# A change to a kernel

A Trainium2 kernel in Tile. Each change is traced through the code before it is run; then its result is given, and at the end why.

## The inputs

From the reference program:

~~~python
D_MODEL = 1024
BATCH = 1
SEQ = 256
DEPTH = 2
POOL_WINDOWS = (2, 4, 8, 16)
POOL_GROUPS = len(POOL_WINDOWS)
POOL_GROUP_DIM = D_MODEL // POOL_GROUPS
POOL_WIDTH = POOL_GROUPS * POOL_GROUP_DIM
ATTN_GROUPS = ((128, 1), (512, 4), (2048, 16))
HEADS_PER_GROUP = 4
N_HEADS = HEADS_PER_GROUP * len(ATTN_GROUPS)
HEAD_DIM = D_MODEL // 8
ATTN_WIDTH = N_HEADS * HEAD_DIM
ATTN_OUT = HEADS_PER_GROUP * HEAD_DIM
Q_BLOCK = 64
NEG_INF = -1e30
N_BUCKETS = 32
MAX_DISTANCE = 1024
D_FF = ((8 * D_MODEL // 3 + 255) // 256) * 256
CONV_WIDTH = 3
EPS = 1e-6
SPLITS = [int(s) for s in np.cumsum([POOL_WIDTH, ATTN_WIDTH, ATTN_WIDTH, ATTN_WIDTH, D_MODEL])]
IN_WIDTH = POOL_WIDTH + 3 * ATTN_WIDTH + 2 * D_MODEL
kernel_name = "hybrid_pool_dilated_attn_convffn_encoder"
_drawn_inputs = setup_inputs
def setup_inputs(seed: int = 0) -> dict:
    key = jax.random.key(seed)
    ks = jax.random.split(key, 16)
    f32 = jnp.float32
    def nrm(k, shape, scale):
        return jax.random.normal(k, shape, f32) * scale
    return {
        "x": nrm(ks[0], (BATCH, SEQ, D_MODEL), 1.0),
        "w_in": nrm(ks[1], (DEPTH, D_MODEL, IN_WIDTH), D_MODEL ** -0.5),
        "w_pool": nrm(ks[2], (DEPTH, POOL_GROUPS, POOL_GROUP_DIM, POOL_GROUP_DIM), POOL_GROUP_DIM ** -0.5),
        "pool_scale": 1.0 + nrm(ks[3], (DEPTH, POOL_WIDTH), 0.02),
        "w_a": nrm(ks[4], (DEPTH, POOL_WIDTH, D_MODEL), POOL_WIDTH ** -0.5),
        "w_b": nrm(ks[5], (DEPTH, ATTN_OUT, D_MODEL), ATTN_OUT ** -0.5),
        "w_o": nrm(ks[6], (DEPTH, D_MODEL, D_MODEL), D_MODEL ** -0.5),
        "norm1": 1.0 + nrm(ks[7], (DEPTH, D_MODEL), 0.02),
        "norm2": 1.0 + nrm(ks[8], (DEPTH, D_MODEL), 0.02),
        "w_up": nrm(ks[9], (DEPTH, D_MODEL, 2 * D_FF), D_MODEL ** -0.5),
        "conv_w": nrm(ks[10], (DEPTH, CONV_WIDTH, D_FF), CONV_WIDTH ** -0.5),
        "conv_b": nrm(ks[11], (DEPTH, D_FF), 0.01),
        "w_down": nrm(ks[12], (DEPTH, D_FF, D_MODEL), D_FF ** -0.5),
        "rel_bias": nrm(ks[13], (N_BUCKETS, N_HEADS), 0.2),
        "norm_f": 1.0 + nrm(ks[14], (D_MODEL,), 0.02),
    }
def setup_inputs(seed=0):
    import zlib
    import numpy as np
    out = dict(_drawn_inputs(seed))
    spreads = {}
    factors = {'pool_scale': 4.464,
     'norm1': 3.899,
     'norm2': 2.82,
     'conv_b': 8.0,
     'rel_bias': 3.55,
     'norm_f': 2.887}
    for name, (base, spread) in spreads.items():
        noise = np.random.default_rng([zlib.crc32(name.encode()), seed]).standard_normal(out[name].shape)
        drawn = base * np.exp(spread * noise) if base else spread * noise
        out[name] = __import__('jax').numpy.asarray(drawn.astype(out[name].dtype))
    for name, factor in factors.items():
        out[name] = (out[name] * factor).astype(out[name].dtype)
    return out
~~~

## The kernel

This version passes the check below. Parts that the changes do not touch are left out, as marked.

~~~python
from contextlib import ExitStack
import numpy as np
import concourse.bass as bass
import concourse.tile as tile
from concourse import mybir
from concourse._compat import with_exitstack
from concourse.masks import make_identity
F32 = mybir.dt.float32
F32R = mybir.dt.float32r
AF = mybir.ActivationFunctionType
ALU = mybir.AluOpType
AX = mybir.AxisListType
P = 128
D = 1024
S = 256
DEPTH = 2
KD = D // P
HD = 128
HPG = 4
NG = 3
NH = HPG * NG
AW = NH * HD
DFF = 2816
NF = DFF // P
EPS = 1e-6
NEG = -(2.0**100)
WINDOWS = (2, 4, 8, 16)
PAD = 8
C_Q, C_K, C_V, C_GP, C_GA = 1024, 1024 + AW, 1024 + 2 * AW, 1024 + 3 * AW, 2048 + 3 * AW
NT = 5
WARM = (5, 1, 2, 1)
PAIRS = (2, 4, 0, 1, 3, 5)
LAG = 6
ENTRY = 4
HALVES = (slice(0, 512), slice(512, D))
SEGMENTS = (HALVES, (slice(0, 512), slice(512, 768), slice(768, D)))
def _buckets(rel):
    n = -rel
    ret = (n < 0).astype(np.int32) * 16
    n = np.abs(n)
    large = 8 + (np.log(np.maximum(n, 1) / 8) / np.log(1024 / 8) * 8).astype(np.int32)
    large = np.minimum(large, 15)
    return (ret + np.where(n < 8, n, large)).astype(np.int32)
# ... lines 44 to 56 left out
def _edge_table():
    rows = []
    for w in WINDOWS:
        h = w // 2
        left = [w / (i + h) for i in range(h)]
        right = [w / (S - i + h) for i in range(S - h + 1, S)]
        rows.append(left + right + [1.0] * (16 - w + 1))
    return np.asarray(rows, np.float32).reshape(1, 64)
class Weights:
    RAW, BUFS, LOOK = 3, 5, 3
    def __init__(self, tc, pool, idle):
        self.tc, self.nc, self.pool, self.idle = tc, tc.nc, pool, idle
        self.loads, self.pieces = [], []
        self.n_loaded, self.n_split, self.n_got = 0, 0, 0
        self.raw, self.split = {}, {}
        self.live = set()
        self.behind, self.n_behind = (), 0
        self.n_scaled, self.gains = 0, None
    def add(self, src, shape, cuts, tag=None):
        n = len(self.loads)
        self.loads.append((src, shape, tag))
        return [(n, cut, c_shape) for cut, c_shape in cuts]
    def use(self, pieces, slots=()):
        slots = list(slots) + [None] * len(pieces)
        self.pieces += [p + (slot,) for p, slot in zip(pieces, slots)]
    def load(self, upto):
        while self.n_loaded < min(upto, len(self.loads)):
            src, shape, tag = self.loads[self.n_loaded]
            name = f"raw{self.n_loaded}"
            if tag is None:
                t = self.pool.tile([P, *shape], F32, tag="raw", bufs=self.RAW, name=name)
            else:
                t = self.idle.tile([P, *shape], F32, tag=tag, name=name)
            self.nc.sync.dma_start(out=t, in_=src)
            self.raw[self.n_loaded] = t
            self.n_loaded += 1
    def load_by(self, n):
        src, shape, tag = self.loads[self.n_loaded]
        t = self.pool.tile([P, *shape], F32, tag="raw", bufs=self.RAW, name=f"raw{self.n_loaded}")
        self.raw[self.n_loaded] = t
        self.n_loaded += 1
        step = shape[0] // n
        for c in range(0, shape[0], step):
            self.nc.sync.dma_start(out=t[:, c : c + step], in_=src[:, c : c + step])
            yield
    def queue_behind(self, insts, n):
        self.behind, self.n_behind = insts, self.n_split + n
    def _split(self, upto):
        nc = self.nc
        first = self.n_split
# ... lines 107 to 122 left out
    def open_next(self):
        nc, i = self.nc, self.n_split
        n, cut, shape, slot = self.pieces[i]
        if slot is None:
            self.live.add(i)
            h, l = (
                self.pool.tile([P, *shape], F32R, tag=tag, bufs=self.BUFS, name=f"{tag}{i}")
                for tag in ("wh", "wl")
            )
        else:
            tag, part, of = (*slot, 0, 1)[:3]
            if part == 0:
                self.shared = self.idle.tile([P, of, 2, *shape], F32R, tag=tag, name=f"{tag}{i}")
# ... lines 136 to 144 left out
        def scaled(j):
            k = (i * shape[0] + j) % KD
            g = self.gains[:, k : k + 1]
            return (
                lambda: nc.scalar.activation(h[:, j], src[:, j], AF.Copy, scale=g),
                lambda: nc.vector.scalar_tensor_tensor(
                    out=l[:, j], in0=src[:, j], scalar=g, in1=h[:, j].bitcast(F32),
                    op0=ALU.mult, op1=ALU.subtract,
                ),
            )
        return [scaled(j) for j in range(shape[0])]
    def get(self, look=LOOK):
        i = self.n_got
        self.n_got += 1
        self._split(i + 1 + look)
        return i, self.split[i]
    def free(self, i):
        self.live.discard(i)
@with_exitstack
def encoder(ctx, tc, x, w_in, w_pool, pool_scale, w_a, w_b, w_o, norm1, norm2, w_up, conv_w,
            conv_b, w_down, rel_bias, norm_f, onehot, edges, out):
    nc = tc.nc
    const = ctx.enter_context(tc.tile_pool(name="const", bufs=1))
    wpool = ctx.enter_context(tc.tile_pool(name="weights", bufs=1))
    big = ctx.enter_context(tc.tile_pool(name="big", bufs=1))
    sm = ctx.enter_context(tc.tile_pool(name="small", bufs=2))
    acc = ctx.enter_context(tc.tile_pool(name="acc", bufs=4, space=bass.MemoryType.PSUM))
    mmp = ctx.enter_context(tc.tile_pool(name="mmp", bufs=4, space=bass.MemoryType.PSUM))
    dram = ctx.enter_context(tc.tile_pool(name="dram", bufs=1, space=bass.MemoryType.DRAM))
    W = Weights(tc, wpool, big)
    def cols(w, c0):
        src = w[:, c0 : c0 + 256].rearrange("(k p) c -> p k c", p=P)
        return W.add(
            src, (8, 256), [((lambda t, j=j: t[:, :, j * P : (j + 1) * P]), (8, P)) for j in (0, 1)]
        )
    def rows(w, r0, n=2, c0=0, width=1024, tag=None, pieces=2):
        src = w[r0 : r0 + n * P, c0 : c0 + width].rearrange("(k p) c -> p k c", p=P)
        h = n // pieces
        return W.add(
            src, (n, width), [((lambda t, j=j: t[:, j * h : (j + 1) * h, :]), (h, width)) for j in range(pieces)],
            tag,
        )
    for l in range(DEPTH):
        for g in range(NG):
            c0 = C_V + g * 512
            slots = (("m2", 0, 2), ("m2", 1, 2), ("ybig",), ("at2",)) if g == 0 else ()
            for j in range(2):
                tag = "k1" if l == 0 and g == 1 and j == 0 else None
                W.use(rows(w_in[l], j * 512, 4, c0, 512, tag), slots[2 * j : 2 * j + 2])
        if l == 0:
            W.n_scaled = len(W.pieces)
        for c in range(3, -1, -1):
            W.use(cols(w_in[l], c * 256))
# ... lines 198 to 221 left out
        for c in range(4):
            W.use(rows(w_o[l], c * 256))
        slots = (("v1",), ("ybig",), ("at2",))
        for j in range(2):
            W.use(rows(w_up[l], j * 512, 4, 0, 512), slots[2 * j : 2 * j + 2])
        for f in range(0, NF, 2):
            a = cols(w_up[l], f * P) if f >= ENTRY else []
            g = cols(w_up[l], DFF + f * P)
            W.use([a[0], g[0], a[1], g[1]] if a else g)
            if f >= LAG:
                W.use(rows(w_down[l], (f - LAG) * P))
        for f in range(NF - LAG, NF, 2):
            W.use(rows(w_down[l], f * P))
    h = const.tile([P, 2, D], F32, name="h")
    xv = x[0].rearrange("(m t) d -> m t d", t=2)
    def gain(src):
        g = sm.tile([P, D], F32, tag="gain", bufs=1, name="gain")
        nc.sync.dma_start(out=g, in_=src.partition_broadcast(P))
        return g
    ident = const.tile([P, P], F32, name="ident")
    mhalf = const.tile([P, 1], F32, name="mhalf")
    gcol = const.tile([P, KD], F32, name="gcol")
    def begin():
        rows8 = sm.tile([KD, P], F32, tag="gain", bufs=1, name="grows")
        nc.scalar.dma_start(out=rows8, in_=norm1[0].rearrange("(k p) -> k p", p=P))
        first, second = W.load_by(4), W.load_by(2)
        def part_of_x(t, n):
            nc.sync.dma_start(out=h[:, t, HALVES[n]], in_=xv[:, t, HALVES[n]])
        part_of_x(0, 0)
        next(first)
        part_of_x(1, 0)
        for _ in range(3):
            next(first)
        part_of_x(0, 1)
        part_of_x(1, 1)
# ... lines 257 to 259 left out
        ones = sm.tile([P, P], F32, tag="s", name="ones")
        nc.vector.memset(ones, 1.0)
        make_identity(nc, ident)
        nc.vector.memset(mhalf, -0.5)
        ps = mmp.tile([P, P], F32, tag="mm", name="gain_ps")
        warm(ps, ones, WARM[0])
        nc.tensor.transpose(ps[:, 0:KD], rows8, ident[:KD, :KD])
        nc.vector.tensor_copy(gcol, ps[:, 0:KD])
        ps = mmp.tile([P, P], F32, tag="mm", name="warm_ps")
        warm(ps, ones, WARM[1])
        return lambda n: warm(ps, ones, n)
    def warm(ps, a, n):
        for _ in range(n):
            nc.tensor.matmul(ps, a, a, start=True, stop=True)
    prm = const.tile([P, DEPTH, 96], F32, name="prm")
    hps = const.tile([P, DEPTH, 8], F32, name="hps")
    edge = const.tile([P, 4, 16], F32, name="edge")
    def load_params():
        nc.sync.dma_start(out=edge.rearrange("p a b -> p (a b)"), in_=edges[0].partition_broadcast(P))
        for l in range(DEPTH):
            rowst = sm.tile([96, P], F32, tag="s", name="prow")
            nc.sync.dma_start(out=rowst[0:66, :], in_=conv_w[l].rearrange("w (f p) -> (w f) p", p=P))
            nc.sync.dma_start(out=rowst[66:88, :], in_=conv_b[l].rearrange("(f p) -> f p", p=P))
            nc.sync.dma_start(out=rowst[88:96, :], in_=pool_scale[l].rearrange("(f p) -> f p", p=P))
            pt = mmp.tile([P, 512], F32, tag="mm", name="prm_ps")
            nc.tensor.transpose(pt[:, :96], rowst, ident[:96, :96])
            nc.vector.tensor_copy(prm[:, l, :], pt[:, :96])
            nc.vector.tensor_scalar_mul(hps[:, l, :], prm[:, l, 88:96], 0.5)
    bt = const.tile([P, HPG, NT * P], F32, name="bt")
    def load_bias():
        oh = big.tile([P, NT * 256], F32, tag="ybig", name="onehot_sb")
        nc.gpsimd.memset(oh, 0.0)
        rb = sm.tile([P, P], F32, tag="s", name="rb")
        nc.gpsimd.memset(rb, 0.0)
        for r in (0, 64):
            nc.sync.dma_start(out=oh[r : r + 33, :], in_=onehot)
            for g in range(NG):
                cc = slice(32 * g, 32 * g + HPG)
                nc.sync.dma_start(out=rb[r : r + 32, cc], in_=rel_bias[:, g * HPG : (g + 1) * HPG])
        for g in range(NG):
            nc.gpsimd.memset(rb[32:33, 32 * g : 32 * g + HPG], 1.0)
        rr = sm.tile([P, P], F32R, tag="ms", name="rr")
        nc.vector.tensor_copy(rr, rb)
        nc.vector.tensor_sub(
            out=rr[64:96], in0=rb[64:96], in1=rr[64:96].bitcast(F32)
        )
        ohr = big.tile([P, NT * 256], F32R, tag="m2", name="onehot_r")
        nc.scalar.copy(out=ohr, in_=oh)
        return rr, ohr
    def build_bias(rr, ohr):
        fsb = big.tile([96, NT * 256], F32, tag="q1", name="fsb")
        for c0, groups in ((0, (0, 0)), (512, (0, 1)), (1024, (2,))):
            width = 256 * len(groups)
            ps = acc.tile([P, 512], F32, tag="acc", name="f_ps")
            nc.tensor.matmul(ps[:, :width], rr, ohr[:, c0 : c0 + width], start=True, stop=True)
            for j, g in enumerate(groups):
                cc = slice(j * 256, (j + 1) * 256)
                rows = slice(32 * g, 32 * g + HPG)
                nc.vector.tensor_copy(fsb[rows, c0 + j * 256 : c0 + (j + 1) * 256], ps[rows, cc])
            yield
        n = HPG * NT * 256
        fd = dram.tile([1, n], F32, name="fd")
        fv = fd[0].rearrange("(h e) -> h e", h=HPG)
        for g, cc in enumerate((slice(0, 768), slice(768, 1024), slice(1024, 1280))):
            nc.sync.dma_start(out=fv[:, cc], in_=fsb[32 * g : 32 * g + HPG, cc])
        sk = dram.tile([P, n + 1], F32, name="sk")
        nc.sync.dma_start(out=sk[:, 0:n], in_=fd[0].partition_broadcast(P))
        for blk, kind in enumerate((2, 0, 1, 3, 4)):
            src = bass.AP(
                sk.tensor, sk.offset + kind * 256 + 127, [[n, P], [NT * 256, HPG], [1, P]]
            )
            nc.sync.dma_start(out=bt[:, :, blk * P : (blk + 1) * P], in_=src)
        yield
    def bias_of(t, hh):
        if t == 0:
            return bt[:, hh, P:].rearrange("p (a b) -> p a b", a=2)
        b = bt[:, hh, 0:256]
        (pstep, pn), _ = b.ap
        return bass.AP(b.tensor, b.offset, [[pstep, pn], [3 * P, 2], [1, 256]])
    class Norm:
        def __init__(self, fin, ahead=None):
            self.fin, self.ahead = fin, ahead
            self.xn = big.tile([P, 2, D], F32, tag="xn", name="xn")
            self.ss = [sm.tile([P, 4], F32, tag="ss", name="ss") for _ in range(2)]
        def add(self, t, n, cc, ps=None):
            ss = self.ss[t]
            if ps is not None:
                nc.vector.tensor_add(out=h[:, t, cc], in0=ps, in1=h[:, t, cc])
            junk = sm.tile([P, 512], F32, tag="s", name="junk")
            nc.scalar.activation(
                junk[:, 0 : cc.stop - cc.start], h[:, t, cc], AF.Square, scale=D**-0.5,
                accum_out=ss[:, n : n + 1],
            )
            if self.ahead is not None:
                nc.vector.tensor_mul(out=self.xn[:, t, cc], in0=h[:, t, cc], in1=self.ahead[:, cc])
            if n == 0:
                nc.gpsimd.tensor_scalar_add(ss[:, 3:4], ss[:, 0:1], EPS)
            else:
                nc.gpsimd.tensor_add(out=ss[:, 3:4], in0=ss[:, 3:4], in1=ss[:, n : n + 1])
            if cc.stop == D:
                r = sm.tile([P, 1], F32, tag="rstd", name="rstd")
# ... lines 361 to 363 left out
    def to_channels(x2, psum, g):
        tag = "acc" if psum is acc else "mm"
        def fin(t, r, xn):
            for n in range(4):
                cc = slice(n * 256, (n + 1) * 256)
                nc.vector.scalar_tensor_tensor(
                    out=xn[:, cc], in0=h[:, t, cc], scalar=r[:, 0:1], in1=g[:, cc],
                    op0=ALU.mult, op1=ALU.mult,
                )
            for n in range(2):
                pt = psum.tile([P, 4, P], F32, tag=tag, name="xt_ps")
                ks = slice(4 * n, 4 * n + 4)
                for k in range(4):
                    c0 = (4 * n + k) * P
                    nc.tensor.transpose(pt[:, k, :], xn[:, c0 : c0 + P], ident)
                oh, ol = (x2[:, ks, part, t, :] for part in (0, 1))
                last = [
                    nc.scalar.copy(out=oh, in_=pt),
                    nc.vector.tensor_sub(out=ol, in0=pt, in1=oh.bitcast(F32)),
                ]
                if n == 0:
                    yield
            if t == 1:
                W.queue_behind(last, 6)
        return fin
    def store(t, r, xn):
        ov = out[0].rearrange("(m t) d -> m t d", t=2)
        nc.vector.tensor_scalar_mul(xn[:, 0:512], xn[:, 0:512], r[:, 0:1])
        nc.sync.dma_start(out=ov[:, t, 0:512], in_=xn[:, 0:512])
        nc.scalar.mul(out=xn[:, 512:], in_=xn[:, 512:], mul=r[:, 0:1])
        nc.sync.dma_start(out=ov[:, t, 512:], in_=xn[:, 512:])
        yield
    def chunk_mm(ps, wh, wl, xh, xl, nk):
        for k in range(nk):
            nc.tensor.matmul(ps, wh(k), xh[:, k], start=(k == 0), stop=False)
            nc.tensor.matmul(ps, wh(k), xl[:, k], start=False, stop=False)
            nc.tensor.matmul(ps, wl(k), xh[:, k], start=False, stop=(k == nk - 1))
    def two_sums(ps, wh, wl, x2, nk):
        for k in range(nk):
            nc.tensor.matmul(ps, wh(k), x2[:, k], start=(k == 0), stop=False)
        for k in range(nk):
            nc.tensor.matmul(ps[:, 1], wl(k), x2[:, k, 0], start=False, stop=(k == nk - 1))
    def proj(x2):
        i, (wh, wl) = W.get()
        ps = mmp.tile([P, 2, S], F32, tag="mm", name="proj_ps")
        two_sums(ps, lambda k: wh[:, k, :], lambda k: wl[:, k, :], x2, KD)
        W.free(i)
        return ps[:, 0], ps[:, 1]
    def halves(a):
        return a.rearrange("p (t m) -> p t m", t=2)
    def in_order(a):
        return a.rearrange("p (m t) -> p t m", t=2)
    def add_up(out, sums):
        nc.scalar.copy(out=out, in_=sums[1])
        nc.vector.tensor_add(out=out, in0=sums[0], in1=out)
    def row_mm(ps, ah, al, wh, wl, first, last):
        nc.tensor.matmul(ps, ah, wh, start=first, stop=False)
        nc.tensor.matmul(ps, ah, wl, start=False, stop=False)
        nc.tensor.matmul(ps, al, wh, start=False, stop=last)
    def residual_mm(parts, n, done, hold=4, fill=None):
        ps = [[acc.tile([P, 512], F32, tag="acc", name="res_ps") for _ in range(2)] for _ in range(2)]
        def one(part, ps_, t, cc, start, stop):
            ah, al, wh, wl = part
            row_mm(ps_, ah[:, t], al[:, t], wh[:, 0, cc], wl[:, 0, cc], start, stop)
        held = []
        for k in range(n):
# ... lines 430 to 432 left out
            if k < n - hold:
                for t in range(2):
                    for c in range(2):
                        one(part, ps[t][c], t, slice(c * 512, c * 512 + 512), k == 0, False)
                W.free(i)
            else:
                held.append((i, part))
            yield
        then, half = None, None
        for t in range(2):
            for m, cc in enumerate(SEGMENTS[t]):
                c, c0 = divmod(cc.start, 512)
                res = ps[t][c][:, c0 : c0 + cc.stop - cc.start]
                if c0:
                    nc.vector.tensor_add(out=h[:, t, cc], in0=res, in1=h[:, t, cc])
                    res = mmp.tile([P, cc.stop - cc.start], F32, tag="mm", name="res2_ps")
                for j, (i, part) in enumerate(held):
                    one(part, res, t, cc, c0 != 0 and j == 0, j == hold - 1)
                if half:
                    run(half)
                    half = None
                if then and m:
                    half = then()
                    next(half)
                    then = None
                then = done(t, m, cc, res) or then
        if half:
            run(half)
        rest = fill() if fill else None
        half = then()
        next(half)
# ... lines 464 to 468 left out
    def run(gen):
        for _ in gen:
            pass
    def v_tile():
        return acc.tile([P, 512], F32, tag="acc", name="v_ps")
    def v_sum(ps, x2, t, n, piece):
        _, (wh, wl) = piece
        passes = [(0, wh, 0), (0, wl, 0), (1, wh, 0), (0, wh, 1), (0, wl, 1), (1, wh, 1)]
        for m, (part, w, j) in enumerate(passes):
            nc.tensor.matmul(
                ps, x2[:, 2 * n + j, part, t, :], w[:, j, :], start=(n + m == 0),
                stop=(n == 3 and m == 5),
            )
    def two_parts(tag, name):
        return big.tile([P, KD, 2, 2, P], F32R, tag=tag, name=name)
    def begin_values_of_x():
        more = begin()
        W.gains = gcol
        raw_x = [
            big.tile([P, KD, 2, P], F32R, tag=tag, name=name) for tag, name in (("xn", "xuh"), ("q1", "xul"))
        ]
        xuh, xul = raw_x
        ss = [sm.tile([P, 4], F32, tag="ss", name="ss") for _ in range(2)]
        rs = [sm.tile([P, 1], F32, tag="rstd", name="rstd") for _ in range(2)]
        def turn_x(t, c0, n=4):
            ks = slice(c0, c0 + n)
            pt = mmp.tile([P, n, P], F32, tag="mm", name="xt_ps")
            for k in range(n):
                nc.tensor.transpose(pt[:, k, :], h[:, t, (c0 + k) * P : (c0 + k + 1) * P], ident)
            def keep():
                nc.scalar.copy(out=xuh[:, ks, t, :], in_=pt)
                nc.vector.tensor_sub(out=xul[:, ks, t, :], in0=pt, in1=xuh[:, ks, t, :].bitcast(F32))
            return keep
        def square(t, n):
            cc = HALVES[n]
            junk = sm.tile([P, 512], F32, tag="p", bufs=3, name="junk")
            if n == 0:
                nc.scalar.activation(
                    junk, h[:, t, cc], AF.Square, scale=D**-0.5, accum_out=ss[t][:, n : n + 1]
                )
            else:
                nc.vector.scalar_tensor_tensor(
                    out=junk, in0=h[:, t, cc], scalar=1.0 / D, in1=h[:, t, cc],
                    op0=ALU.mult, op1=ALU.mult, accum_out=ss[t][:, n : n + 1],
                )
            if n == 0:
                nc.gpsimd.tensor_scalar_add(ss[t][:, 3:4], ss[t][:, 0:1], EPS)
            else:
                nc.gpsimd.tensor_add(out=ss[t][:, 3:4], in0=ss[t][:, 3:4], in1=ss[t][:, 1:2])
                return nc.gpsimd.tensor_tensor(out=rs[t], in0=ss[t][:, 3:4], in1=mhalf, op=ALU.pow)
        def whole(n, tag):
            ks = slice(4 * n, 4 * n + 4)
            f = big.tile([P, 4, 2, P], F32, tag=tag, name="xu")
            nc.vector.tensor_add(out=f, in0=xuh[:, ks].bitcast(F32), in1=xul[:, ks].bitcast(F32))
            return f
        ps = [v_tile() for _ in range(2)]
        chunks, pieces = {}, []
        def split(k):
            if k % 2 == 0:
                pieces.append(W.n_split)
                chunks[k], chunks[k + 1] = W.open_next()
            return chunks[k]
        def product(t, k, kind):
            wh, wl = W.split[pieces[k // 2]]
            a, w = {"hh": (xuh, wh), "lh": (xul, wh), "hl": (xuh, wl)}[kind]
            first = k == 0 and kind == "hh"
            last = k == KD - 1 and kind == ("lh" if t else "hl")
            return nc.tensor.matmul(ps[t], a[:, k, t, :], w[:, k % 2, :], start=first, stop=last)
        def both(k):
            hi, lo = split(k)
            hi()
            return lo()
        def products(*steps):
            for t, k, kinds in steps:
                for kind in kinds:
                    last = product(t, k, kind)
            return last
        keep = turn_x(0, 0, 2), turn_x(0, 2, 2)
        more(WARM[2])
        keep[0]()
        both(0)
        keep[1]()
        products((0, 0, ("hh", "lh")))
        keep = turn_x(1, 0)
        products((0, 0, ("hl",)))
        more(WARM[3])
        keep()
        both(1)
        products((1, 0, ("hh", "hl", "lh")), *((t, 1, ("hh", "lh", "hl")) for t in range(2)))
        both(2)
        products(*((t, 2, ("hh", "lh", "hl")) for t in range(2)))
        keep = turn_x(0, 4)
        both(3)
# ... lines 562 to 565 left out
        keep()
        products((0, 3, ("hh", "lh", "hl")))
        keep = turn_x(1, 4)
        both(4)
        keep()
        W.load(5)
        products((1, 3, ("hh", "lh", "hl")), (0, 4, ("hh", "lh", "hl")))
        both(5)
        pool = square(1, 1)
        products((1, 4, ("hh", "lh", "hl")), (0, 5, ("hh", "lh", "hl")))
        for k in range(6, KD):
            both(k)
            products((1, k - 1, ("hh", "lh", "hl")), (0, k, ("hh", "lh", "hl")))
        f1 = whole(1, "k0")
        pe = products((1, KD - 1, ("hh", "hl", "lh")))
        W.load(6)
        W.n_got = W.n_split
# ... lines 583 to 587 left out
    def first_values(rs, raw_x, fs, done, pe, keep_values):
        xuh, xul = raw_x
        x2 = two_parts("x", "x2")
        rows = mmp.tile([P, 2, P], F32, tag="mm", name="r_ps")
        with tc.issue_after(pe.ins):
            for t in range(2):
                nc.tensor.transpose(rows[:, t, :], rs[t][:, 0:1].to_broadcast([P, P]), ident)
        for k in range(0, KD, 2):
            f = fs[k // 4][:, k % 4 : k % 4 + 2]
# ... lines 597 to 601 left out
            oh, ol = (x2[:, k : k + 2, part] for part in (0, 1))
            nc.scalar.copy(out=oh, in_=f)
            nc.vector.tensor_sub(out=ol, in0=f, in1=oh.bitcast(F32))
        ps = done
        for g in range(NG):
            held = [W.get() for _ in range(4)] if g + 1 < NG else []
            for t in range(2):
                keep_values(t, g, ps[t], rs)
            ps = [v_tile() for _ in range(2)]
            for t in range(2):
                for n, (_, (wh, wl)) in enumerate(held):
                    for j in range(2):
                        k = 2 * n + j
                        for m, (a, w) in enumerate(((xuh, wh), (xuh, wl), (xul, wh))):
                            nc.tensor.matmul(
                                ps[t], a[:, k, t, :], w[:, j, :], start=(k + m == 0),
                                stop=(k == KD - 1 and m == 2),
# ... lines 619 to 622 left out
    for l in range(DEPTH):
        vh = big.tile([P, 2, 512], F32R, tag="v0", name="vh")
        vl = big.tile([P, 2, 512], F32R, tag="gates", name="vl")
        v = big.tile([P, 2, 2 * 512], F32, tag="v1", name="v")
        def keep_values(t, g, ps, r=None):
            out = v[:, t, (g - 1) * 512 : g * 512] if g else vh[:, t]
            if r is None:
                nc.scalar.copy(out=out, in_=ps)
                if g == 0:
                    nc.vector.tensor_sub(out=vl[:, t], in0=ps, in1=vh[:, t].bitcast(F32))
            else:
                nc.scalar.mul(out=out, in_=ps, mul=r[t][:, 0:1])
                if g == 0:
# ... lines 636 to 639 left out
        if l == 0:
            with tc.manual_schedule():
                begun = begin_values_of_x()
            x2 = first_values(*begun, keep_values)
        else:
            for g in range(NG):
                held = begun[0] if g == 0 else [W.get() for _ in range(4)]
                for t in range(2):
                    if g + t == 0:
                        ps = begun[1]
                    else:
                        ps = v_tile()
                        for n in range(4):
# ... lines 653 to 661 left out
        plh = big.tile([P, KD, 2, P], F32R, tag="ybig", name="plh")
        pll = big.tile([P, KD, 2, P], F32R, tag="xn", name="pll")
        pooled = {}
        for gi in range(3, -1, -1):
            w = WINDOWS[gi]
            u = sm.tile([P, 2, S + 2 * PAD], F32, tag="u", name="u")
# ... lines 668 to 675 left out
            while sh < w:
                nxt = sm.tile([P, 2, S + 2 * PAD], F32, tag="us", name="us")
# ... lines 678 to 687 left out
            if hw > 1:
                e = edge[:, gi, hw : w - 1].unsqueeze(1).to_broadcast([P, 2, hw - 1])
                r = slice(o + S - hw + 1, o + S)
                nc.vector.tensor_mul(out=cur[:, :, r], in0=cur[:, :, r], in1=e)
            pd = sm.tile([P, 2, S], F32, tag="us", name="pd")
# ... lines 693 to 697 left out
            pd = pd.rearrange("p k (m t) -> p k t m", t=2)
            nc.scalar.copy(out=ph, in_=pd)
            nc.vector.tensor_sub(out=pl, in0=pd, in1=ph.bitcast(F32))
            pooled[gi] = (ph, pl)
        def pool_out(po2):
            for j in range(2):
                i, (wh, wl) = W.get()
                for gg in range(2):
                    ph, pl = pooled[2 * j + gg]
                    for oc in range(2):
                        ps = mmp.tile([P, 2, P], F32, tag="mm", name="pool_ps")
                        cc = slice(oc * P, (oc + 1) * P)
                        chunk_mm(
                            ps, lambda k: wh[:, 2 * gg + k, cc], lambda k: wl[:, 2 * gg + k, cc], ph, pl, 2
# ... lines 712 to 717 left out
                            op0=ALU.mult, op1=ALU.subtract,
                        )
                    if gg:
                        W.free(i)
                    yield
        qh = big.tile([P, HPG, 2, P], F32R, tag="q0", name="qh")
        kh = big.tile([P, HPG, 2, P], F32R, tag="k0", name="kh")
        q = big.tile([P, NH - HPG, 2, P], F32, tag="q1", name="q")
        kk = big.tile([P, NH - HPG, 2, P], F32, tag="k1", name="k")
        at2 = big.tile([P, HPG, 2, 2, P], F32R, tag="at2", name="at2")
        probs, ptiles = {}, {}
        def scores(hh):
            for t in range(2):
                ps = acc.tile([P, 512], F32, tag="acc", name="s_ps")
                for m, (a, b) in enumerate(((qh, kh), (qh, kl), (ql, kh))):
                    nc.tensor.matmul(
                        ps[:, 0:256], a[:, hh, t, :], b[:, hh].rearrange("p t m -> p (t m)"),
                        start=(m == 0), stop=(m == 2),
                    )
                for g in (1, 2):
                    nc.tensor.matmul(
                        ps[:, 128 + g * 128 : 256 + g * 128], q[:, (g - 1) * HPG + hh, t, :],
                        kk[:, (g - 1) * HPG + hh, t, :],
                        start=True, stop=True,
                    )
                s = sm.tile([P, 512], F32, tag="s", name="s")
                nc.vector.tensor_add(
                    out=s.rearrange("p (a b) -> p a b", a=2), in0=ps.rearrange("p (a b) -> p a b", a=2),
                    in1=bias_of(t, hh),
                )
                nm = sm.tile([P, 1], F32, tag="nm", name="nm")
                nc.vector.tensor_reduce(out=nm, in_=s, axis=AX.X, op=ALU.max, negate=True)
                z = sm.tile([P, 1], F32, tag="z", name="z")
                p = sm.tile([P, 512], F32, tag="p", bufs=3, name="p")
                nc.scalar.activation(p, s, AF.Exp, bias=nm[:, 0:1], accum_out=z)
                rz = sm.tile([P, 1], F32, tag="rz", name="rz")
                nc.vector.reciprocal(rz, z)
                nc.vector.tensor_scalar(
                    out=p, in0=p, scalar1=rz[:, 0:1], scalar2=0.5, op0=ALU.mult, op1=ALU.mult
                )
                probs[hh, t] = p
        def turn(hh):
            pth = sm.tile([P, 2, 2, P], F32R, tag="pth", bufs=1, name="pth")
            ptl = sm.tile([P, 2, 2, P], F32R, tag="us", name="ptl")
            pt = sm.tile([P, 2, 2, P], F32, tag="pt", bufs=1, name="pt")
            for t in range(2):
                ps = acc.tile([P, 4, P], F32, tag="acc", name="pt_ps")
                for b in range(4):
                    nc.tensor.transpose(ps[:, b, :], probs[hh, t][:, b * P : (b + 1) * P], ident)
                nc.scalar.copy(out=pth[:, :, t, :], in_=ps[:, 0:2, :])
                if t == 0:
                    nc.scalar.copy(out=pt[:, :, t, :], in_=ps[:, 2:4, :])
                else:
                    nc.vector.tensor_copy(pt[:, :, t, :], ps[:, 2:4, :])
                nc.vector.tensor_sub(
                    out=ptl[:, :, t, :], in0=ps[:, 0:2, :], in1=pth[:, :, t, :].bitcast(F32)
                )
            ptiles[hh] = pth, ptl, pt
        def weigh(hh):
            pth, ptl, pt = ptiles[hh]
            ps = acc.tile([P, 2, P], F32, tag="acc", name="o_ps")
            for kc in range(2):
                c = slice(hh * P, (hh + 1) * P)
                for m, (a, b) in enumerate(((vh, pth), (vh, ptl), (vl, pth))):
                    nc.tensor.matmul(ps, a[:, kc, c], b[:, kc], start=(kc + m == 0), stop=False)
            for g in (1, 2):
                hd = (g - 1) * HPG + hh
                for t in range(2):
                    nc.tensor.matmul(
                        ps[:, t, :], v[:, t, hd * P : (hd + 1) * P], pt[:, g - 1, t, :],
                        start=False, stop=(g == 2 and t == 1),
                    )
            oh, ol = at2[:, hh, 0], at2[:, hh, 1]
            nc.scalar.copy(out=oh, in_=ps)
            nc.vector.tensor_sub(out=ol, in0=ps, in1=oh.bitcast(F32))
        steps = []
        for pair in ((0, 1), (2, 3)):
            a, b = pair
            steps += [(scores, a), (turn, a), (scores, b), (weigh, a), (turn, b), (weigh, b)]
        def step():
            if steps:
                f, hh = steps.pop(0)
                f(hh)
        for m, c in enumerate(PAIRS):
            if m == 1:
                po2 = two_parts("m2", "po2")
                pool_parts = pool_out(po2)
            if m == 2:
                qkl = big.tile([P, 2, HPG, 2, P], F32R, tag="xn", name="qkl")
                ql, kl = qkl[:, 0], qkl[:, 1]
            for n in range(4):
                if m == 1:
                    next(pool_parts)
                src, rest = (halves(a) for a in proj(x2))
                hd = 2 * c + n % 2
                scale = HD**-0.5 if n < 2 else 1.0
                if hd < HPG:
                    hi, lo = ((qh, ql) if n < 2 else (kh, kl))
                    nc.scalar.mul(out=hi[:, hd], in_=src, mul=scale)
                    nc.vector.scalar_tensor_tensor(
                        out=lo[:, hd], in0=src, scalar=scale, in1=hi[:, hd].bitcast(F32),
                        op0=ALU.mult, op1=ALU.subtract,
                    )
                    nc.vector.scalar_tensor_tensor(
                        out=lo[:, hd], in0=rest, scalar=scale, in1=lo[:, hd].bitcast(F32),
                        op0=ALU.mult, op1=ALU.add,
                    )
                else:
                    o = (q if n < 2 else kk)[:, hd - HPG]
                    nc.scalar.mul(out=o, in_=rest, mul=scale)
                    nc.vector.scalar_tensor_tensor(
                        out=o, in0=src, scalar=scale, in1=o, op0=ALU.mult, op1=ALU.add
                    )
                if m >= 3 and n % 2:
                    step()
        pa = big.tile([P, KD, S], F32, tag="ybig", name="pa")
        for c in range(KD):
            add_up(pa[:, c, :], proj(po2))
            if c not in (1, 6):
                step()
        assert not steps
        gates = big.tile([P, 4, S], F32, tag="gates", name="gates")
        def gate(c):
            th = gates[:, c % 4, :]
            add_up(th, proj(x2))
            nc.scalar.activation(th, th, AF.Tanh, scale=0.5)
            return th
        for c in range(KD):
            th = gate(c)
            nc.vector.scalar_tensor_tensor(
                out=pa[:, c, :], in0=th, scalar=1.0, in1=pa[:, c, :], op0=ALU.add, op1=ALU.mult
            )
        m2 = big.tile([P, 2, KD, 2, P], F32R, tag="m2", name="m2")
        mh, ml = m2[:, 0], m2[:, 1]
        for c4 in range(2):
            ths = [gate(4 * c4 + j) for j in range(4)]
            for j2 in range(2):
                i, (wh, wl) = W.get()
                for j in range(2):
                    c = 4 * c4 + 2 * j2 + j
                    ps = mmp.tile([P, 2, S], F32, tag="mm", name="b_ps")
                    cc = slice(j * P, (j + 1) * P)
                    two_sums(ps, lambda k: wh[:, k, cc], lambda k: wl[:, k, cc], at2, 4)
                    m = sm.tile([P, S], F32, tag="u", name="m")
                    add_up(m, (ps[:, 0], ps[:, 1]))
# ... lines 863 to 866 left out
                    m = halves(m)
                    nc.scalar.copy(out=mh[:, c], in_=m)
                    nc.vector.tensor_sub(out=ml[:, c], in0=m, in1=mh[:, c].bitcast(F32))
                W.free(i)
        x2 = two_parts("x", "x2")
        norm = Norm(to_channels(x2, acc, g2))
        entry = []
        def begin_mlp():
            ps, held = v_tile(), [W.get() for _ in range(4)]
            for n in range(3):
                v_sum(ps, x2, 0, n, held[n])
            entry.extend((held, ps))
            return lambda: v_sum(ps, x2, 0, 3, held[3])
        run(residual_mm(lambda k: (mh[:, k], ml[:, k]), KD, norm.add, fill=begin_mlp))
        g1 = gain(norm1[l + 1] if l + 1 < DEPTH else norm_f)
        acth, actl = (
            [
                big.tile([P, n, 2, P], F32R, tag=f"{tag}{j}", name=f"act{tag}{j}")
                for j, n in enumerate((HPG, NH - HPG))
            ]
            for tag in "qk"
        )
        acts = {}
        a_first = big.tile([P, ENTRY, S], F32, tag="gates", name="a_first")
        def keep_entry(ps):
            r = sm.tile([P, ENTRY * P], F32, tag="p", bufs=3, name="a_rows")
            nc.scalar.copy(out=r, in_=ps)
            return r
        def turn_entry(t, r):
            pt = mmp.tile([P, ENTRY, P], F32, tag="mm", name="a_turn")
            for f in range(ENTRY):
                nc.tensor.transpose(pt[:, f, :], r[:, f * P : (f + 1) * P], ident)
            av = a_first.rearrange("p f (m t) -> p f m t", t=2)[:, :, :, t]
            nc.vector.tensor_copy(av, pt)
        held, ps = entry
        first = keep_entry(ps)
        ps = v_tile()
        for n in range(4):
            v_sum(ps, x2, 1, n, held[n])
            if n == 1:
                turn_entry(0, first)
        for i, _ in held:
            W.free(i)
        last = keep_entry(ps)
        g_first = [proj(x2)]
        turn_entry(1, last)
        def up(f):
            w0, w1, w2, b = (prm[:, l, j * NF + f : j * NF + f + 1] for j in range(4))
            if f < ENTRY:
                a = a_first[:, f, :]
            else:
                a = sm.tile([P, S], F32, tag="u", name="a")
                add_up(in_order(a), [halves(b) for b in proj(x2)])
            sums = g_first.pop() if f == 0 else proj(x2)
            y = sm.tile([P, S], F32, tag="s", name="y")
            nc.scalar.activation(y, a, AF.Identity, bias=b, scale=w1)
            nc.vector.scalar_tensor_tensor(
                out=y[:, 1:], in0=a[:, : S - 1], scalar=w0, in1=y[:, 1:], op0=ALU.mult, op1=ALU.add
            )
            nc.vector.scalar_tensor_tensor(
                out=y[:, : S - 1], in0=a[:, 1:], scalar=w2, in1=y[:, : S - 1],
                op0=ALU.mult, op1=ALU.add,
            )
            g = sm.tile([P, 2, P], F32, tag="p", bufs=3, name="g")
            add_up(g, [halves(a) for a in sums])
            c = float(np.sqrt(2.0 / np.pi))
            y2 = sm.tile([P, S], F32, tag="us", name="y2")
            nc.scalar.activation(y2, y, AF.Square, scale=float(np.sqrt(0.044715)))
            nc.vector.scalar_tensor_tensor(
                out=y2, in0=y2, scalar=1.0, in1=y, op0=ALU.add, op1=ALU.mult
            )
            nc.scalar.activation(y2, y2, AF.Tanh, scale=c)
            nc.vector.scalar_tensor_tensor(
                out=y2, in0=y2, scalar=1.0, in1=y, op0=ALU.add, op1=ALU.mult
            )
            nc.vector.scalar_tensor_tensor(
                out=g, in0=in_order(y2), scalar=0.5, in1=g, op0=ALU.mult, op1=ALU.mult
            )
            n = f % NH
            ah, al = (x[n >= HPG][:, n - HPG * (n >= HPG)] for x in (acth, actl))
            nc.scalar.copy(out=ah, in_=g)
            nc.vector.tensor_sub(out=al, in0=g, in1=ah.bitcast(F32))
            acts[f] = (ah, al)
        late = {}
        begun = []
        def begin_values():
            ps, held = v_tile(), [W.get() for _ in range(4)]
            for n in range(3):
                v_sum(ps, x2, 0, n, held[n])
            begun.extend((held, ps))
            return lambda: v_sum(ps, x2, 0, 3, held[3])
        down = residual_mm(
            lambda k: acts[k], NF, lambda *a: late["norm"].add(*a),
            fill=begin_values if l + 1 < DEPTH else None,
        )
        for f in range(0, NF, 2):
# ... lines 963 to 967 left out
        if l + 1 < DEPTH:
            x2 = two_parts("x", "x2")
            late["norm"] = Norm(to_channels(x2, mmp, g1))
        else:
            late["norm"] = Norm(store, g1)
        run(down)
_INS = ['x', 'w_in', 'w_pool', 'pool_scale', 'w_a', 'w_b', 'w_o', 'norm1', 'norm2', 'w_up', 'conv_w',
        'conv_b', 'w_down', 'rel_bias', 'norm_f']
_OUTS = [((1, S, D), 'float32')]
def kernel(**inputs):
# ... lines 978 to 984 left out
    for name, a in given.items():
        arrays[f"in_{name}_dram"] = a
        args.append(
            nc.dram_tensor(f"in_{name}_dram", a.shape, mybir.dt.from_np(a.dtype), kind="ExternalInput").ap()
        )
    for i, (shape, dtype) in enumerate(_OUTS):
        dt = mybir.dt.from_np(np.dtype(dtype))
        args.append(nc.dram_tensor(f"out_{i}_dram", shape, dt, kind="ExternalOutput").ap())
    with tile.TileContext(nc) as tc:
        encoder(tc, *args)
    r = _run(nc, [arrays], core_ids=[0])
    got = tuple(r.results[0][f"out_{i}_dram"] for i in range(len(_OUTS)))
    return got[0]
~~~

## The check

Each version is built for the chip and then run in the instruction-level simulator with its race detector on. The run must end, and the outputs must be finite and agree with the reference within bounds. A version can fail by a data race, a semaphore race, a deadlock, NaN or inf, wrong values, a read of memory that it has not written, or a refusal by the build. The simulator fills memory that was never written with NaN and refuses most reads of bytes that still belong to an earlier tile. Tile gives a tile its slot at its first write; tiles of one tag take their slots in the order in which the code first writes them, while other ready work may be reordered; a deadlock over slots is found when the kernel is built.

## Change 1, to the kernel above

~~~diff
--- before.py
+++ after.py
@@ -298,7 +298,7 @@
                 nc.sync.dma_start(out=rb[r : r + 32, cc], in_=rel_bias[:, g * HPG : (g + 1) * HPG])
         for g in range(NG):
             nc.gpsimd.memset(rb[32:33, 32 * g : 32 * g + HPG], 1.0)
-        rr = sm.tile([P, P], F32R, tag="ms", name="rr")
+        rr = big.tile([P, P], F32R, tag="at2", name="rr")
         nc.vector.tensor_copy(rr, rb)
         nc.vector.tensor_sub(
             out=rr[64:96], in0=rb[64:96], in1=rr[64:96].bitcast(F32)
@@ -479,6 +479,11 @@
                 ps, x2[:, 2 * n + j, part, t, :], w[:, j, :], start=(n + m == 0),
                 stop=(n == 3 and m == 5),
             )
+    def blocks(out, in_, quarters):
+        for i in quarters:
+            for j in range(4):
+                a, b = slice(32 * i, 32 * i + 32), slice(32 * j, 32 * j + 32)
+                nc.vector.transpose(out=out[b, :, :, a], in_=in_[a, :, :, b])
     def two_parts(tag, name):
         return big.tile([P, KD, 2, 2, P], F32R, tag=tag, name=name)
     def begin_values_of_x():
@@ -501,7 +506,7 @@
             return keep
         def square(t, n):
             cc = HALVES[n]
-            junk = sm.tile([P, 512], F32, tag="p", bufs=3, name="junk")
+            junk = sm.tile([P, 512], F32, tag="s", name="junk")
             if n == 0:
                 nc.scalar.activation(
                     junk, h[:, t, cc], AF.Square, scale=D**-0.5, accum_out=ss[t][:, n : n + 1]
@@ -727,6 +732,7 @@
         at2 = big.tile([P, HPG, 2, 2, P], F32R, tag="at2", name="at2")
         probs, ptiles = {}, {}
         def scores(hh):
+            probs[hh] = sm.tile([P, 2, 512], F32, tag="s", name="probs")
             for t in range(2):
                 ps = acc.tile([P, 512], F32, tag="acc", name="s_ps")
                 for m, (a, b) in enumerate(((qh, kh), (qh, kl), (ql, kh))):
@@ -740,7 +746,7 @@
                         kk[:, (g - 1) * HPG + hh, t, :],
                         start=True, stop=True,
                     )
-                s = sm.tile([P, 512], F32, tag="s", name="s")
+                s = probs[hh][:, t]
                 nc.vector.tensor_add(
                     out=s.rearrange("p (a b) -> p a b", a=2), in0=ps.rearrange("p (a b) -> p a b", a=2),
                     in1=bias_of(t, hh),
@@ -748,31 +754,27 @@
                 nm = sm.tile([P, 1], F32, tag="nm", name="nm")
                 nc.vector.tensor_reduce(out=nm, in_=s, axis=AX.X, op=ALU.max, negate=True)
                 z = sm.tile([P, 1], F32, tag="z", name="z")
-                p = sm.tile([P, 512], F32, tag="p", bufs=3, name="p")
+                p = s
                 nc.scalar.activation(p, s, AF.Exp, bias=nm[:, 0:1], accum_out=z)
                 rz = sm.tile([P, 1], F32, tag="rz", name="rz")
                 nc.vector.reciprocal(rz, z)
                 nc.vector.tensor_scalar(
                     out=p, in0=p, scalar1=rz[:, 0:1], scalar2=0.5, op0=ALU.mult, op1=ALU.mult
                 )
-                probs[hh, t] = p
-        def turn(hh):
-            pth = sm.tile([P, 2, 2, P], F32R, tag="pth", bufs=1, name="pth")
-            ptl = sm.tile([P, 2, 2, P], F32R, tag="us", name="ptl")
-            pt = sm.tile([P, 2, 2, P], F32, tag="pt", bufs=1, name="pt")
-            for t in range(2):
-                ps = acc.tile([P, 4, P], F32, tag="acc", name="pt_ps")
-                for b in range(4):
-                    nc.tensor.transpose(ps[:, b, :], probs[hh, t][:, b * P : (b + 1) * P], ident)
-                nc.scalar.copy(out=pth[:, :, t, :], in_=ps[:, 0:2, :])
-                if t == 0:
-                    nc.scalar.copy(out=pt[:, :, t, :], in_=ps[:, 2:4, :])
-                else:
-                    nc.vector.tensor_copy(pt[:, :, t, :], ps[:, 2:4, :])
-                nc.vector.tensor_sub(
-                    out=ptl[:, :, t, :], in0=ps[:, 0:2, :], in1=pth[:, :, t, :].bitcast(F32)
-                )
-            ptiles[hh] = pth, ptl, pt
+        def turn(hh, n):
+            if n == 0:
+                ptiles[hh] = sm.tile([P, 4, 2, P], F32, tag="pt", bufs=1, name="pt")
+            pt = ptiles[hh]
+            blocks(
+                pt.rearrange("p c t q -> p t c q"), probs[hh].rearrange("p t (c k) -> p t c k", c=4),
+                range(2 * n, 2 * n + 2),
+            )
+            if n:
+                pth = sm.tile([P, 2, 2, P], F32R, tag="us", name="pth")
+                ptl = sm.tile([P, 2, 2, P], F32R, tag="us", name="ptl")
+                nc.scalar.copy(out=pth, in_=pt[:, 0:2])
+                nc.vector.tensor_sub(out=ptl, in0=pt[:, 0:2], in1=pth.bitcast(F32))
+                ptiles[hh] = pth, ptl, pt[:, 2:4]
         def weigh(hh):
             pth, ptl, pt = ptiles[hh]
             ps = acc.tile([P, 2, P], F32, tag="acc", name="o_ps")
@@ -790,14 +792,16 @@
             oh, ol = at2[:, hh, 0], at2[:, hh, 1]
             nc.scalar.copy(out=oh, in_=ps)
             nc.vector.tensor_sub(out=ol, in0=ps, in1=oh.bitcast(F32))
-        steps = []
-        for pair in ((0, 1), (2, 3)):
-            a, b = pair
-            steps += [(scores, a), (turn, a), (scores, b), (weigh, a), (turn, b), (weigh, b)]
+        steps = [(scores, 0), (scores, 1)]
+        for hh in range(HPG):
+            steps += [(turn, hh, 0), (turn, hh, 1)]
+            if hh + 2 < HPG:
+                steps.append((scores, hh + 2))
+            steps.append((weigh, hh))
         def step():
             if steps:
-                f, hh = steps.pop(0)
-                f(hh)
+                f, *which = steps.pop(0)
+                f(*which)
         for m, c in enumerate(PAIRS):
             if m == 1:
                 po2 = two_parts("m2", "po2")
@@ -828,14 +832,14 @@
                     nc.vector.scalar_tensor_tensor(
                         out=o, in0=src, scalar=scale, in1=o, op0=ALU.mult, op1=ALU.add
                     )
-                if m >= 3 and n % 2:
+                if m >= 3 and (m, n) != (3, 0):
                     step()
         pa = big.tile([P, KD, S], F32, tag="ybig", name="pa")
         for c in range(KD):
             add_up(pa[:, c, :], proj(po2))
-            if c not in (1, 6):
+            if c not in (0, 4):
                 step()
-        assert not steps
+        assert not steps, steps
         gates = big.tile([P, 4, S], F32, tag="gates", name="gates")
         def gate(c):
             th = gates[:, c % 4, :]
@@ -888,8 +892,9 @@
         )
         acts = {}
         a_first = big.tile([P, ENTRY, S], F32, tag="gates", name="a_first")
-        def keep_entry(ps):
-            r = sm.tile([P, ENTRY * P], F32, tag="p", bufs=3, name="a_rows")
+        rows_of_a = big.tile([P, 2, ENTRY * P], F32, tag="m2", name="a_rows")
+        def keep_entry(t, ps):
+            r = rows_of_a[:, t]
             nc.scalar.copy(out=r, in_=ps)
             return r
         def turn_entry(t, r):
@@ -899,7 +904,7 @@
             av = a_first.rearrange("p f (m t) -> p f m t", t=2)[:, :, :, t]
             nc.vector.tensor_copy(av, pt)
         held, ps = entry
-        first = keep_entry(ps)
+        first = keep_entry(0, ps)
         ps = v_tile()
         for n in range(4):
             v_sum(ps, x2, 1, n, held[n])
@@ -907,7 +912,7 @@
                 turn_entry(0, first)
         for i, _ in held:
             W.free(i)
-        last = keep_entry(ps)
+        last = keep_entry(1, ps)
         g_first = [proj(x2)]
         turn_entry(1, last)
         def up(f):
~~~

### Trace

1. Hunks, in order.
   - `rr`: moves from `sm` tag "ms" to `big` tag "at2", 512 B per partition.
   - `blocks`: new helper of VectorE 32x32 transposes.
   - `square`: `junk` goes from tag "p" (3 buffers) to "s" (2).
   - `scores`: one `probs[hh]` of [P, 2, 512] in "s" holds both t; `s` and `p` become views of it.
   - `turn(hh, n)`: two halves by `blocks` into `pt` [P, 4, 2, P], then `pth` and `ptl`, both in "us". No TensorE transposes or "acc" banks remain here.
   - `steps` and `step`: new list, `f, *which`.
   - Step calls: `m >= 3 and (m, n) != (3, 0)`, then `c not in (0, 4)`.
   - `keep_entry(t, ps)`: rows go into `rows_of_a`, tag "m2", 4 KiB.

2. `rr` in "at2". The other users of the tag are the piece with slot `("at2",)`, the attention tile `at2`, and the w_up piece. Could `rr` still be live when `at2` is first written? `rr` is read only by the matmul in `build_bias`, whose result goes to `fsb` in tag "q1". The attention `q` has the same tag and is written from m = 0, whereas `at2` is written first in `weigh`. The call sites of `load_bias` and `build_bias` are in left-out lines, so the order against the weight piece is not shown. Size is no issue: `at2` is 4*2*2*128*4 = 8192 B.

3. `blocks`. The input view is `in_[a, :, :, b]`, shape [32, 2, 4, 32]; the output view is `out[b, :, :, a]`, the same shape. Element (q, t, c, k) lands at pt[k, c, t, q]: partition quarter i of the queries becomes free quarter i, and key quarter j becomes partition quarter j. The loops give 2 x 4 = 8 transposes per half and 16 in all, covering all of `pt`. The Trainium skill gives VectorE a 32x32-block transpose from SBUF to SBUF, which is this shape. There is one tensor input, so the two-input quadrant hang cannot arise here. `weigh` reads `b[:, kc]` as [P, 2, P] and `pt[:, g - 1, t, :]`; with `pt[:, 2:4]` returned, both match the old layout.

4. `junk` in "s". `ones` holds one "s" slot until its last warm-up matmul, `more(WARM[3])`. Could a square need that slot earlier, in a manually ordered stream? The visible `square(1, 1)` comes after `both(5)`, later than `more(WARM[3])`. The other squares are in left-out lines; no printed line places one before the warm-ups, and each junk tile has a single accessor, so it is released at once.

5. In-place `probs`. For one t: `tensor_add` writes s, `tensor_reduce` reads it, Exp reads and writes it at identical addresses, `tensor_scalar` rescales it. Every pair is a tracked dependency on one tile. Slots: probs[0] and probs[1] fill the two "s" buffers. probs[2] needs probs[0] released, which happens after `turn(0, 1)`, earlier in the list than `scores(2)`. probs[3] likewise follows `turn(1, 1)`. No slot cycle.

6. `pt` (one buffer) and "us" (two). `turn(1, 0)` writes the next `pt` after `weigh(0)` has been issued; `pth` and `ptl` of head 1 follow at `turn(1, 1)`. Nothing else between takes "us" while a pair is live. Closed by `steps.append((weigh, hh))` preceding the next head's turns.

7. Step count. List: 2 + 4*2 + 2 + 4 = 16. Calls: m = 3 gives n = 1, 2, 3; m = 4 and m = 5 give 4 each, 11 together; the `pa` loop gives 8 - 2 = 6; total 17. The seventeenth finds an empty list and does nothing, so `assert not steps, steps` holds.

8. Space of the visible tags in `sm`: "s" +4096, "p" 3*(2048 - 1024) = -3072, "pth" -2048, "pt" +2048, "ms" -1024 if nothing else uses it. The sum is about 0 bytes, and no printed line uses "p" above 1024 B now.

9. Timing of the steps against the projections. Does each `scores(hh)` run after the heads it reads exist? It reads `q[:, (g - 1) * HPG + hh, ...]` and the same `kk` index for g = 1, 2, so projected heads hh, 4 + hh and 8 + hh. Heads are written at `hd = 2 * c + n % 2` with `PAIRS = (2, 4, 0, 1, 3, 5)`:
   - m = 0: 4, 5; m = 1: 8, 9; m = 2: 0, 1; m = 3: 2, 3; m = 4: 6, 7; m = 5: 10, 11.
   - n = 0, 1 write q and n = 2, 3 write k.

   Head 0 needs 0, 4, 8 and head 1 needs 1, 5, 9, all done at m = 2. Head 2 needs 2, 6, 10 and head 3 needs 3, 7, 11, complete only within m = 5.

10. Running the calls by hand:
   - (3, 1): `scores(0)`, inputs complete.
   - (3, 2): `scores(1)`, inputs complete.
   - (3, 3): `turn(0, 0)`.
   - (4, 0): `turn(0, 1)`.
   - (4, 1): `scores(2)`.

   At (4, 1) q heads 6 and 7 have been written (n = 0, 1 of c = 3). `kk` head 6 is written at (4, 2). q head 10 is written at (5, 0) and `kk` head 10 at (5, 2). So the g = 1 matmul reads `kk[:, 2]` before its first write, and the g = 2 matmul reads `q[:, 6]` and `kk[:, 6]` before theirs.

11. Could Tile move those matmuls behind the later writes? Dependencies follow the order in which the code issues accesses; a read issued before a write is ordered ahead of it, not after. The old calls had `n % 2` and a list that put `scores(2)` seventh, in the `pa` loop after m = 5, which is why it was safe there.

12. What those bytes hold: in layer 0 `q` takes tag "q1", where `xul` and `fsb` lived, and `kk` takes "k1", used by a raw weight load. The regions for heads 6 and 10 were never written under the new tiles, so they are old-tile bytes or NaN fill. The check refuses the read in either case. `scores(3)` comes after `weigh(0)` at (4, 2), `turn(1, 0)` at (4, 3) and `turn(1, 1)` at (5, 0), so at (5, 1), before `kk` heads 7 and 11: the same fault again.

13. `rows_of_a` in "m2": its first write follows `run(residual_mm(...))`, the last reader of `mh` and `ml`; `turn_entry(1, last)` is its last read. The next "m2" weight pieces belong to the next layer's values, opened late in the down phase. No fault appears there.

14. Weighing: the early `scores(2)` is certain on every schedule and is met in layer 0, ahead of anything possible in the hidden lines around `rr`. The forecast is a read of bytes that this tile has not written.

Verdict before the run: it reads memory that it has not written, or goes out of bounds (chance of passing: 3 in 100).

### Result

The version read memory that it had not written, or went out of bounds.

~~~text
RuntimeError: Attempt to read data for sbuf tensor k_767 (id: 118) accessed memory that's potentially conflicting with
  - raw2_102 (line 89, id: 20)
~~~

## Trying a fix

Step 10 found this fault. `k_767` is `kk`, whose `kk[:, 2]` holds head 6, read at (4, 1) but written at (4, 2). `raw2_102` is the third raw load, earlier holder of tag "k1". `scores(2)` must follow (5, 2), and `scores(3)` must follow (5, 3).

~~~diff
--- before.py
+++ after.py
@@ -793,10 +793,9 @@
             nc.scalar.copy(out=oh, in_=ps)
             nc.vector.tensor_sub(out=ol, in0=ps, in1=oh.bitcast(F32))
-        steps = [(scores, 0), (scores, 1)]
-        for hh in range(HPG):
-            steps += [(turn, hh, 0), (turn, hh, 1)]
-            if hh + 2 < HPG:
-                steps.append((scores, hh + 2))
-            steps.append((weigh, hh))
+        steps = []
+        for pair in ((0, 1), (2, 3)):
+            steps += [(scores, hh) for hh in pair]
+            for hh in pair:
+                steps += [(turn, hh, 0), (turn, hh, 1), (weigh, hh)]
         def step():
             if steps:
@@ -833,5 +832,5 @@
                         out=o, in0=src, scalar=scale, in1=o, op0=ALU.mult, op1=ALU.add
                     )
-                if m >= 3 and (m, n) != (3, 0):
+                if m >= 3 and (m, n) > (3, 1):
                     step()
         pa = big.tile([P, KD, S], F32, tag="ybig", name="pa")
~~~

Eight steps on heads 0 and 1 fill (3, 2) to (5, 1). `scores(2)` then runs at (5, 2) and `scores(3)` at (5, 3), each after its last key write. The remaining six fill the `pa` loop, so 16 calls meet 16 steps. Both earlier "s" tiles are released before reuse, and each `weigh` precedes the next `turn`. Space is unchanged. The remaining risk is a fault in the transposes or `rr` that the first one hid. Chance of passing: 85 in 100.

The patched version passed the check.

The run confirms that the order cures the fault: 16 calls meet 16 steps, with both late `scores` calls after their keys. It does not test either hunk alone, and the patched version was not run on a chip. Given up are the call at (3, 1) and the place of `scores(2)` and `scores(3)` between the turns and `weigh` of heads 0 and 1.

## Why change 1 failed

Two rules decide it. The check refuses most reads of bytes that still belong to an earlier tile, this matmul's among them, and Tile does not move a read behind a write of the same bytes that the code issues later.

Before the change, six calls came before the `pa` loop and `scores(2)` was seventh in the list, so every head was already projected.

The code shows that a chip would be harmed too: the matmul would multiply by stale weight bytes (not run).

The trace in hindsight. Steps 9 to 11 decided it, and the cause is the real one.

Step 12 is false in "before `kk` heads 7 and 11": at (5, 1) `kk` head 7 was already written at (4, 3); only `kk` head 11 was missing, written at (5, 3). Its "The regions for heads 6 and 10 were never written under the new tiles" is false for q head 6, which was written at (4, 0), as step 10 says.

Step 2 is false in "`rr` is read only by the matmul in `build_bias`": the `tensor_sub` in `load_bias` also reads `rr[64:96].bitcast(F32)`.

Step 14 is wrong in "ahead of anything possible in the hidden lines around `rr`": `rr` feeds `bt`, which `scores(0)` already reads, and a deadlock over slots is found when the kernel is built.

Steps 2 and 4 rested on left-out lines, and step 13 guessed when the "m2" pieces open. The patched version keeps `rr` in "at2", `junk` in "s", `blocks`, the moved rows in "m2" and the space, so the check accepts them.

To carry over. When a change moves deferred steps earlier into a producing loop, run the calls by hand and compare each step's reads, index by index, with the iteration that writes them; in this kernel Tile did not move the early read behind the later write.
